# A change to a kernel

A Trainium2 kernel in Tile. Each change is traced through the code before it is run; then its result is given, and at the end why.

## The inputs

From the reference program:

~~~python
D_MODEL = 1024
BATCH = 1
SEQ = 512
DEPTH = 1
DEC_BATCH = 8
DEC_SEQ = 1
PAST_LEN = 1024
PAGE_SIZE = 128
N_HEADS = 8
HEAD_DIM = 64
D_ATTN = N_HEADS * HEAD_DIM
D_CONV = 512
CONV_W = 3
D_FF = -(-8 * D_MODEL // (3 * 256)) * 256
Q_BLOCK = 128
ALPHA = (2 * DEPTH) ** 0.25
BETA = (8 * DEPTH) ** -0.25
LN_EPS = 1e-5
SCALE = HEAD_DIM ** -0.5
OFF_Q = 0
OFF_K = OFF_Q + D_ATTN
OFF_V = OFF_K + D_ATTN
OFF_F = OFF_V + D_ATTN
OFF_H = OFF_F + N_HEADS
OFF_B = OFF_H + D_CONV
OFF_C = OFF_B + D_CONV
OFF_G = OFF_C + D_CONV
D_IN = OFF_G + 2 * D_MODEL
kernel_name = "fox_shortconv_gated_hybrid_step"
~~~

The reference program's inputs, by name, type and shape:

~~~text
x_prompt: float32 [1, 512, 1024]
x_sample: float32 [8, 1, 1024]
cache_k: float32 [1, 80, 128, 8, 64]
cache_v: float32 [1, 80, 128, 8, 64]
cache_logf: float32 [1, 80, 128, 8]
state_conv: float32 [1, 8, 2, 512]
page_table: int32 [8, 8]
w_in: float32 [1, 1024, 5128]
b_f: float32 [1, 8]
b_gate: float32 [1, 2048]
conv_w: float32 [1, 3, 512]
w_attn_proj: float32 [1, 512, 1024]
w_conv_proj: float32 [1, 512, 1024]
w_out: float32 [1, 1024, 1024]
ln1_g: float32 [1, 1024]
ln1_b: float32 [1, 1024]
w_gate_up: float32 [1, 1024, 5632]
w_down: float32 [1, 2816, 1024]
ln2_g: float32 [1, 1024]
ln2_b: float32 [1, 1024]
~~~

## The kernel

This version passes the check below.

~~~python
import heapq
import itertools
from contextlib import ExitStack
import numpy as np
import concourse.bass as bass
import concourse.tile as tile
from concourse import mybir
F32 = mybir.dt.float32
F32R = mybir.dt.float32r
I32 = mybir.dt.int32
AF = mybir.ActivationFunctionType
ALU = mybir.AluOpType
AX = mybir.AxisListType
P = 128
TP = 512
TS = 8
T = TP + TS
NA = T // 2
NH = 8
HD = 64
D = 1024
KD = D // P
DFF = 2816
KF = DFF // P
ALPHA = 2.0 ** 0.25
EPS = 1e-5
SCALE = HD ** -0.5
NPOOL = 80
ND = 4
NCH = HD // ND
NEG = -1.0e30
O0 = 512 - NA
BY_HAND = {mybir.EngineType.PE, mybir.EngineType.DVE, mybir.EngineType.Activation}
LAG = 1.2
STEP, LAG_T, LAG_V = 2.6, 5.0, 2.4
LAG_D, SLACK, RING = 9.0, 0.2, 6.4
NF1, NSP, NF2, NS2 = 2, 4, 5, 4
SEQ = "q0 f q1 k0 v0 q2 q3 k1 v1 c0 h0 k2 v2 b0 c1 h1 b1 k3 v3 c2 h2 b2 c3 h3 b3 g0 g1"
COUNT = itertools.count()
def r(ap):
    return ap.bitcast(F32)
class Vec:
    def __init__(self, s):
        self.s = s
    def __getattr__(self, name):
        f, s = getattr(self.s.nc.vector, name), self.s
        def call(out, *a, **k):
            n = 1
            for x in out.shape[1:]:
                n *= x
            rate = 6.4e-3 if name == "reciprocal" else 0.53e-3 if name == "tensor_scalar" else 1.05e-3
            s.dve = max(s.dve, s.pe) + 0.07 + n * rate
            return f(out, *a, **k)
        return call
class K:
    def __init__(self, tc, wpool, psum, plan):
        self.tc, self.nc, self.wpool, self.psum = tc, tc.nc, wpool, psum
        self.plan, self.raw, self.hl, self.kept = iter(plan), [], [], {}
        self.pe, self.dve, self.later, self.fill = 0.0, 0.0, [], []
        self.v, self.extra = Vec(self), 0.0
    def after(self, us, fn, *args, must=True):
        heapq.heappush(self.later, (self.pe + us, next(COUNT), must, fn, args))
    def chain(self, *steps, must=True):
        us = 0
        for dt, fn in steps:
            us += dt
            self.after(us, fn, must=must)
    def fire(self):
        _, _, _, fn, args = heapq.heappop(self.later)
        fn(*args)
    def run(self, us):
        end, self.extra = self.pe + us + self.extra, 0.0
        while self.later and self.later[0][0] <= end:
            self.pe = max(self.pe, self.later[0][0])
            self.fire()
        self.pe = max(self.pe, end)
        while self.fill and self.fill[0][0] <= self.pe and self.dve < self.pe + SLACK:
            self.fill.pop(0)[1]()
    def drain(self, every=False):
        while any(e[2] or every for e in self.later) or every and self.fill:
            if self.later and not (every and self.fill and self.fill[0][0] < self.later[0][0]):
                self.pe = max(self.pe, self.later[0][0])
                self.fire()
            else:
                self.fill.pop(0)[1]()
    def hi(self, hi, src):
        self.nc.scalar.copy(hi, src)
    def lo(self, lo, src, hi):
        self.v.tensor_tensor(lo, src, r(hi), ALU.subtract)
    def split(self, hi, lo, src, lag=LAG):
        self.hi(hi, src)
        self.after(lag, self.lo, lo, src, hi)
    def load(self):
        w = next(self.plan, None)
        if w is not None:
            n = w.shape[-1]
            t = self.wpool.tile([P, 1024], F32, tag="wr", bufs=3, name="wr")
            self.nc.sync.dma_start(t[:, :n], w)
            self.raw.append((t, n, w))
    def prepare(self):
        if not self.raw:
            return
        t, n, w = self.raw.pop(0)
        h, l = self.kept.get(id(w)) or [self.wpool.tile([P, 1024], F32R, tag=g, bufs=2, name=g) for g in ("wh", "wl")]
        cols = [slice(0, n // 2), slice(n // 2, n)]
        steps = [(self.hi, h[:, c], t[:, c]) for c in cols] + [(self.lo, l[:, c], t[:, c], h[:, c]) for c in cols]
        self.hl.append((h, l, w, steps))
    def weights(self, want, us):
        if not self.hl:
            self.prepare()
        h, l, w, steps = self.hl.pop(0)
        assert w is want
        while steps:
            self.step(steps)
        self.load()
        self.after(0.1 * us, self.next_split, us)
        return h, l
    def next_split(self, us):
        self.prepare()
        if self.hl:
            steps = self.hl[-1][3]
            for n in range(4):
                self.after(0.15 * us * n + (0.1 * us if n > 1 else 0), self.step, steps)
    def step(self, steps):
        if steps:
            fn, *args = steps.pop(0)
            fn(*args)
    def mm(self, outs, w, xh, xl, ks, off=0, start=True, stop=True):
        nc = self.nc
        wh, wl = w
        nk = len(ks)
        for n, k in enumerate(ks):
            c = off + n * P
            for p, (a, b) in enumerate(((wh, xh), (wh, xl), (wl, xh))):
                for ap, c0 in outs:
                    nc.tensor.matmul(ap, a[:, c:c + P], b[k][:, c0:c0 + ap.shape[-1]],
                                     start=start and n == 0 and p == 0, stop=stop and n == nk - 1 and p == 2)
            self.run(KT * len(outs))
    def ps_full(self):
        t = self.psum.tile([P, 1024], F32, tag="ps", bufs=2, name="ps")
        return t[:, O0:O0 + T], [(t[:, O0:512], 0), (t[:, 512:512 + T - NA], NA)]
    def ps_one(self):
        return self.psum.tile([P, 512], F32, tag="b1", bufs=4, name="b1")
KT = 0.333
class Norm:
    def __init__(self, s, c0, y, res, nf, pool, ones, gb, out):
        self.s, self.nc, self.c0, self.c = s, s.nc, c0, slice(c0, c0 + NA)
        self.y, self.res, self.nf, self.pool, self.ones, self.gb, self.out = y, res, nf, pool, ones, gb, out
    def t(self, name, bufs=2):
        return self.pool.tile([P, NA], F32, tag="ln" + name, bufs=bufs, name="ln" + name)
    def acc(self, m):
        nc, v, ym = self.nc, self.s.v, self.y[:, m, self.c]
        if m == 0:
            self.Q, self.E = self.t("Q"), ym
            nc.scalar.activation(self.Q, ym, AF.Square)
            return
        q = self.t("q")
        nc.scalar.activation(q, ym, AF.Square)
        if m == KD - 1:
            self.last = ym, q
            return
        self.s.after(LAG, v.tensor_tensor, self.Q, self.Q, q, ALU.add)
        e, self.E = self.E, self.t("E") if m == 1 else self.E
        v.tensor_tensor(self.E, e, ym, ALU.add)
    def add(self, m, ps):
        v, ym, nf = self.s.v, self.y[:, m, self.c], self.nf
        if m >= nf:
            v.tensor_tensor(ym, ym, ps, ALU.add)
            self.acc(m)
            return
        v.scalar_tensor_tensor(ym, self.res[:, m, self.c], ALPHA, ps, ALU.mult, ALU.add)
        if m == 0:
            self.S = ym
        else:
            p, self.S = self.S, self.t("S") if m == 1 else self.S
            v.tensor_tensor(self.S, p, ym, ALU.add)
    def shift(self):
        nc, nf = self.nc, self.nf
        sp = self.s.ps_one()[:, 0:NA]
        nc.tensor.matmul(sp, self.ones[:, 1, :], self.S, start=True, stop=True)
        self.sh = self.t("sh")
        nc.scalar.mul(self.sh, sp, 1.0 / (nf * P))
        for m in range(nf, KD):
            self.s.after(0.6 + 1.3 * (m - nf), self.ahead, m)
        self.s.after(0.9, self.first)
    def ahead(self, m):
        self.s.v.scalar_tensor_tensor(self.y[:, m, self.c], self.res[:, m, self.c], ALPHA, self.sh,
                                      ALU.mult, ALU.subtract)
    def first(self):
        for n in range(self.nf):
            y = self.y[:, n, self.c]
            self.s.v.tensor_tensor(y, y, self.sh, ALU.subtract)
            self.acc(n)
    def stats(self):
        nc = self.nc
        self.dl, self.v2 = self.s.ps_one()[:, 0:NA], self.s.ps_one()[:, 0:NA]
        for ap, parts in ((self.dl, (self.E, self.last[0])), (self.v2, (self.Q, self.last[1]))):
            for n, x in enumerate(parts):
                nc.tensor.matmul(ap, self.ones[:, 0, :], x, start=n == 0, stop=n == 1)
        self.var, self.rs, self.nd = self.t("var", 1), self.t("S"), self.t("sh")
        nc.scalar.activation(self.var, self.dl, AF.Square)
    def stats2(self):
        self.s.v.scalar_tensor_tensor(self.var, self.v2, EPS, self.var, ALU.add, ALU.subtract)
        self.nc.scalar.activation(self.var, self.var, AF.Sqrt)
    def stats3(self):
        self.s.v.reciprocal(self.rs, self.var)
        self.s.v.tensor_tensor(self.nd, self.dl, self.rs, ALU.mult)
    def finish(self, m, g=2):
        v = self.s.v
        rs, nd = (x.unsqueeze(1).to_broadcast([P, g, NA]) for x in (self.rs, self.nd))
        ym = self.y[:, m:m + g, self.c]
        v.tensor_tensor(ym, ym, rs, ALU.mult)
        v.tensor_tensor(ym, ym, nd, ALU.subtract)
        self.out(m, g, self.c, self.gb)
    def end(self, lag, step):
        self.s.chain((lag, self.stats), (0.5, self.stats2), (0.8, self.stats3))
        for n, m in enumerate(range(0, KD, 2)):
            self.s.after(lag + 1.4 + step * n, self.finish, m)
def build(ctx, tc, i, o):
    nc = tc.nc
    def W(n):
        return w_in[n]
    w_in = [i["w_in"][n] for n in range(40)]
    w_f = i["w_f"]
    w_pa, w_pc = ([i[n][m] for m in range(4)] for n in ("w_pa", "w_pc"))
    w_out = [i["w_out"][m] for m in range(KD)]
    w_gu = [i["w_gu"][m] for m in range(2 * KF)]
    cuts = ((0, 8), (8, 16), (16, 22))
    w_down = [[i["w_down"][m][:, a * P:b * P] for a, b in cuts] for m in range(KD)]
    Q, KK, V, HH, B, C, G = 0, 4, 8, 12, 16, 20, 24
    first = {"q": Q, "k": KK, "v": V, "h": HH, "b": B, "c": C, "g": G + KD}
    seq = [(n[0], int(n[1:] or 0)) for n in SEQ.split()]
    plan = [w_f if n == "f" else W(first[n] + j) for n, j in seq]
    early = sum(n == "g" for n, _ in seq)
    conv_out = []
    for m in range(early, KD):
        conv_out.append((m, [p for p in range(4) if 2 * p + 1 <= m and all(p not in c for _, c in conv_out)]))
        plan += [W(G + KD + m)] + [w_pc[p] for p in conv_out[-1][1]]
    plan += [W(G + m) for m in range(KD)] + w_pa + w_out
    plan += w_gu[:2 * NSP] + w_gu
    plan += [c for m in range(NF2) for c in w_down[m]]
    plan += [c for _ in range(2) for m in range(NF2, KD) for c in w_down[m]]
    const = ctx.enter_context(tc.tile_pool(name="const", bufs=1, side="left"))
    wpool = ctx.enter_context(tc.tile_pool(name="w", bufs=1, side="left"))
    psum = ctx.enter_context(tc.tile_pool(name="psum", bufs=1, space=bass.MemoryType.PSUM))
    dram = ctx.enter_context(tc.tile_pool(name="dram", bufs=1, space=bass.MemoryType.DRAM))
    s = K(tc, wpool, psum, plan)
    v = s.v
    full_us, half_us = 2 * KD * KT, KD * KT
    vec = const.tile([P, 64], F32, name="vec")
    ident = const.tile([P, P], F32, name="ident")
    ones = const.tile([P, 2, P], F32, name="ones")
    era1 = ExitStack()
    xp = era1.enter_context(tc.tile_pool(name="xp", bufs=1, side="right"))
    rawp = era1.enter_context(tc.tile_pool(name="rawp", bufs=1, side="right"))
    sgp = era1.enter_context(tc.tile_pool(name="sgp", bufs=1, side="right"))
    dec = era1.enter_context(tc.tile_pool(name="dec", bufs=1, side="right"))
    att_ctx = ExitStack()
    qp = att_ctx.enter_context(tc.tile_pool(name="qp", bufs=1, side="right"))
    xraw_ctx = ExitStack()
    xraw = xraw_ctx.enter_context(tc.tile_pool(name="xraw", bufs=1, side="right"))
    s.load()
    s.prepare()
    first_split = s.hl[0][3]
    s.step(first_split)
    xh, xl = [], []
    for k in range(KD):
        xr = xraw.tile([P, T], F32, name=f"xr{k}")
        nc.sync.dma_start(xr, i["xT"][:, k, :])
        h = xp.tile([P, T], F32R, name=f"xh{k}")
        l = xp.tile([P, T], F32R, name=f"xl{k}")
        s.hi(h, xr)
        if k == 0:
            s.step(first_split)
            s.step(first_split)
        s.lo(l, xr, h)
        if k == 1:
            s.step(first_split)
        xh.append(h)
        xl.append(l)
    s.load()
    s.dve = 0
    nc.gpsimd.dma_start(vec, i["vec"])
    nc.gpsimd.dma_start(ident, i["cst"][:, 0:P])
    cpad = P + TP
    nc.gpsimd.memset(ones[:, 0, :], 1.0 / D)
    nc.gpsimd.memset(ones[:, 1, :], 1.0)
    bg = vec[:, 0:16]
    cw = vec[:, 16:28]
    bf = vec[0:NH, 60:61]
    lng = vec[:, 28:60]
    def gb(n):
        return lambda m: [lng[:, (n + e) * KD + m:(n + e) * KD + m + 1] for e in range(2)]
    aT = rawp.tile([P, 4, T], F32, name="aT")
    cbT = rawp.tile([P, 4, T], F32, name="cbT")
    d_cst = dec.tile([P, 8], F32, name="d_cst")
    nc.gpsimd.dma_start(d_cst, i["cst"][:, cpad:cpad + 8])
    hcol, m0, mneg = d_cst[:, 0:1], d_cst[:, 1:2], d_cst[:, 2:3]
    pt = dec.tile([P, 4], I32, name="pt")
    nc.gpsimd.dma_start(pt, i["pt"])
    hc = dec.tile([P, NCH], I32, name="hc")
    nc.gpsimd.dma_start(hc, i["hc"])
    pts = dec.tile([P, 4], F32, name="pts")
    idx = dec.tile([P, 4, NCH], I32, name="idx")
    nc.gpsimd.tensor_scalar(pts, pt, float(NH * NCH), None, ALU.mult)
    for j in range(4):
        nc.gpsimd.tensor_scalar(idx[:, j, :], hc, pts[:, j:j + 1], None, ALU.add)
    lidx = dec.tile([P, 4], I32, name="lidx")
    nc.gpsimd.tensor_scalar(lidx, pt, 8.0, hcol, ALU.mult, ALU.add)
    lf = dec.tile([P, 512], F32, name="lf")
    for j in range(4):
        nc.gpsimd.indirect_dma_start(lf[:, j * P:(j + 1) * P], None, i["clf"],
                                     bass.IndirectOffsetOnAxis(lidx[:, j:j + 1], 0))
    def swap(src, name, n=1):
        t = dec.tile([P, n], F32, name=name)
        v.tensor_copy(t[0:64, :], src[64:128, :])
        v.tensor_copy(t[64:128, :], src[0:64, :])
        return t
    def expand(t, n, w):
        m = dram.tile([TS, NH * w], F32, name="m_" + t.name)
        nc.sync.dma_start(m, n)
        for half in range(2):
            nc.sync.dma_start(t[half * 64:half * 64 + 64, :], m.rearrange("b (h w) -> (b h) w", h=NH))
    def rows(t, src):
        ps = s.ps_one()
        for j in range(4):
            nc.tensor.transpose(ps[0:TS, j * P:(j + 1) * P], src[:, j, :], ident)
        n = dec.tile([TS, 512], F32, tag="nat", bufs=1, name="nat")
        v.tensor_copy(n, ps[0:TS, :])
        expand(t, n, HD)
    qd, kd, vd = (dec.tile([P, HD], F32, name=n) for n in ("qd", "kd", "vd"))
    qs, ks, vs = (dec.tile([P, 4, TS], F32, name=n) for n in ("qs", "ks", "vs"))
    lfn = dec.tile([P, 1], F32, name="lfn")
    logfs = dec.tile([NH, TS], F32, name="logfs")
    lfs = dec.tile([TS, NH], F32, name="lfs")
    qraw = qp.tile([P, 4, T], F32, name="qraw")
    xraw_ctx.close()
    att = att_ctx.enter_context(tc.tile_pool(name="att", bufs=1, side="right", reuse_waits="tile"))
    def proj(w):
        full, outs = s.ps_full()
        s.mm(outs, s.weights(w, full_us), xh, xl, range(KD))
        return full
    def query(j):
        nc.scalar.mul(qraw[:, j, :], proj(W(Q + j)), SCALE)
        s.after(LAG, v.tensor_copy, qs[:, j, :], qraw[:, j, TP:T])
    def forget(_):
        ps = proj(w_f)
        z, a, e, u, w1, w2 = (att.tile([NH, T], F32, tag=g, bufs=n, name="fz")
                              for g, n in (("sc", 4),) * 4 + (("cc", 1), ("cu", 1)))
        aux = [att.tile([NH, 2, TP], F32R, tag=g, bufs=2, name="aux") for g in ("pTh", "pTl", "pTh")]
        nc.gpsimd.memset(r(aux[1]), 1.0)
        nc.scalar.activation(z, ps[0:NH, :], AF.Identity, bias=bf)
        act = nc.scalar.activation
        logf, csum = a, e
        def one():
            v.scalar_tensor_tensor(a, z, -1.0, z, ALU.mult, ALU.max)
        def two():
            v.tensor_scalar(u, e, 1.0, None, ALU.add)
        def three():
            v.tensor_scalar(w2, u, -1.0, None, ALU.add)
            v.tensor_tensor(w2, e, w2, ALU.subtract)
        def four():
            v.tensor_tensor(w2, w2, u, ALU.mult)
            v.tensor_tensor(w1, w1, w2, ALU.add)
            v.scalar_tensor_tensor(logf, z, 0.0, w1, ALU.min, ALU.subtract)
            nc.sync.dma_start(o["logf"], logf)
            v.tensor_copy(logfs, logf[:, TP:T])
            v.tensor_tensor_scan(csum[:, 0:TP], ones[0:NH, 1, 0:1].to_broadcast([NH, TP]), logf[:, 0:TP], 0.0,
                                 ALU.mult, ALU.add)
            v.tensor_copy(aux[0][:, 0, :], csum[:, 0:TP])
        def five():
            v.tensor_tensor(aux[0][:, 1, :], csum[:, 0:TP], r(aux[0][:, 0, :]), ALU.subtract)
            v.tensor_scalar(aux[2], r(aux[0]), -1.0, None, ALU.mult)
            for n in range(3):
                nc.sync.dma_start(auxd[:, 2 * n:2 * n + 2, :], r(aux[n]))
        s.chain((1.0, one), (1.0, lambda: act(e, a, AF.Exp, scale=-1.0)), (1.0, two),
                (0.6, lambda: act(w1, u, AF.Ln)), (0.2, three),
                (0.8, lambda: act(u, w1, AF.Exp, scale=-1.0)), (1.0, four), (0.7, five), (4.0, forget_rows))
    auxd = dram.tile([NH, 6, TP], F32, name="auxd")
    def forget_rows():
        pz = s.ps_one()
        nc.tensor.transpose(pz[0:TS, 0:NH], logfs, ident[0:NH, 0:NH])
        v.tensor_copy(lfs, pz[0:TS, 0:NH])
        expand(lfn, lfs, 1)
    NB = 2
    Q2, QB, K2, KB = ([att.tile([P, 2, TP], F32R, name=f"{n}_{b}") for b in range(NB)] for n in ("Q2", "QB", "K2", "KB"))
    for b in range(NB):
        for t in (QB[b], KB[b]):
            nc.gpsimd.memset(r(t[0:64, 1, :]), 0.0)
    o2 = [(64, 0), (0, 1)]
    mask = att.tile([P, TP], F32, name="mask")
    nc.gpsimd.dma_start(mask, i["cst"][:, P:P + TP])
    V2 = att.tile([P, 4, NH, P], F32R, name="V2")
    def value(j):
        ps = proj(W(V + j))
        raw = att.tile([P, T], F32, tag="kvr", bufs=2, name="vraw")
        nc.scalar.copy(raw, ps)
        nc.sync.dma_start(o["vT"][:, j, :], raw)
        s.after(LAG, v.tensor_copy, vs[:, j, :], raw[:, TP:T])
        s.after(1.5, value_rows, j, raw)
    def value_rows(j, raw):
        tr = s.ps_one()
        for kb in range(4):
            nc.tensor.transpose(tr[:, kb * P:(kb + 1) * P], raw[:, kb * P:(kb + 1) * P], ident)
        s.extra += 0.24
        tv = tr.rearrange("p (k h d) -> p k h d", k=4, h=2)
        s.split(V2[:, :, 2 * j:2 * j + 2, 0:HD], V2[:, :, 2 * j:2 * j + 2, HD:P], tv)
    def key(j):
        b = j % NB
        ps = proj(W(KK + j))
        raw = att.tile([P, T], F32, tag="kvr", bufs=2, name="kraw")
        nc.scalar.copy(raw, ps)
        s.after(LAG, v.tensor_copy, ks[:, j, :], raw[:, TP:T])
        nc.sync.dma_start(o["kT"][:, j, :], raw)
        for hh in range(2):
            h = 2 * j + hh
            p0, sl = o2[hh]
            nc.sync.dma_start(r(QB[b][p0:p0 + 4, sl, :]), auxd[h, 0:4, :])
            nc.sync.dma_start(r(KB[b][p0:p0 + 4, sl, :]), auxd[h, 2:6, :])
            me = slice(hh * 64, hh * 64 + 64)
            ot = slice(64 - hh * 64, 128 - hh * 64)
            q, k = qraw[me, j, 0:TP], raw[me, 0:TP]
            at = 0.6 + 2.4 * hh
            s.after(at, s.split, Q2[b][me, hh, :], Q2[b][ot, hh, :], q)
            s.after(at + 0.6, s.split, K2[b][me, hh, :], KB[b][me, hh, :], k)
            s.after(at + 1.2, nc.scalar.copy, K2[b][ot, hh, :], k)
            s.after(at + 1.8, nc.scalar.copy, QB[b][me, hh, :], q)
    class Unit:
        def __init__(self, j, hh, g):
            self.j, self.hh, self.g, self.b = j, hh, g, j % NB
        def scores(self, e):
            b, hh, qb = self.b, self.hh, 2 * self.g + e
            if e == 0:
                self.h = att.tile([P, 4, 2 * P], F32R, tag="pTh", bufs=2, name="pTh")
                self.l = att.tile([P, 4, 2 * P], F32R, tag="pTl", bufs=2, name="pTl")
            kk = slice(0, 68) if hh == 0 else slice(0, P)
            n, q0 = (qb + 1) * P, qb * P
            sp = s.ps_one()
            nc.tensor.matmul(sp[:, :n], Q2[b][:, hh, q0:q0 + P], K2[b][:, hh, :n], start=True, stop=False)
            nc.tensor.matmul(sp[:, :n], QB[b][kk, hh, q0:q0 + P], KB[b][kk, hh, :n], start=False, stop=True)
            s.extra += n / 1200
            sc = att.tile([P, T], F32, tag="sc", bufs=4, name="sc")
            st = att.tile([P, 4], F32, tag="st", bufs=6, name="st")
            v.tensor_tensor_reduce(sc[:, :n], sp[:, :n], mask[:, TP - n:TP], -1.0, 3.0e38,
                                   ALU.add, ALU.min, st[:, 0:1])
            s.chain((0.4, lambda: nc.scalar.activation(sc[:, :n], sc[:, :n], AF.Exp, bias=st[:, 0:1], scale=-1.0,
                                                       accum_out=st[:, 1:2])),
                    (LAG, lambda: v.reciprocal(st[:, 2:3], st[:, 1:2])),
                    (0.1, lambda: nc.scalar.mul(sc[:, :n], sc[:, :n], st[:, 2:3])))
            s.after(LAG_T, self.turn, e, sc)
        def turn(self, e, sc):
            qb = 2 * self.g + e
            n = (qb + 1) * P
            tr = s.ps_one()
            for kb in range(qb + 1):
                nc.tensor.transpose(tr[:, kb * P:(kb + 1) * P], sc[:, kb * P:(kb + 1) * P], ident)
            s.extra += 0.06 * (qb + 1)
            tv = tr[:, :n].rearrange("p (k q) -> p k q", k=qb + 1)
            s.split(*(x[:, 0:qb + 1, e * P:(e + 1) * P] for x in (self.h, self.l)), tv)
            if e == 1:
                s.after(LAG_V, self.values)
        def values(self):
            j, hh, g = self.j, self.hh, self.g
            nk = 2 * g + 2
            pv = s.ps_one()
            for kb in range(nk):
                c0 = P if kb == nk - 1 else 0
                for n, pT in enumerate((self.h, self.l)):
                    nc.tensor.matmul(pv[:, c0:2 * P], V2[:, kb, 2 * j + hh, :], pT[:, kb, c0:],
                                     start=kb == 0 and n == 0, stop=kb == nk - 1 and n == 1)
            s.extra += 0.22 * nk
            tmp = att.tile([64, 2 * P], F32, tag="pvt", bufs=2, name="pvt")
            nc.scalar.copy(tmp, pv[64:128, 0:2 * P])
            s.after(0.8, v.tensor_tensor, aT[hh * 64:hh * 64 + 64, j, g * 2 * P:(g + 1) * 2 * P], pv[0:64, 0:2 * P],
                    tmp, ALU.add)
    free = [0.0]
    def attention(j):
        at = max(s.pe + 4.6, free[0])
        for n, (g, hh, e) in enumerate((g, hh, e) for g in range(2) for hh in range(2) for e in range(2)):
            if e == 0:
                u = Unit(j, hh, g)
            s.after(at - s.pe, u.scores, e)
            at += STEP
        free[0] = at
    cvo = rawp.tile([P, 4, 10], F32, name="cvo")
    stt = rawp.tile([P, 4, 2, TS], F32, name="stt")
    nc.gpsimd.dma_start(stt, i["st"])
    nc.sync.dma_start(o["cv1"], stt[:, :, 1, :])
    cc = {}
    def conv_c(j):
        c = att.tile([P, T], F32, tag="cc", bufs=1, name="cc")
        nc.scalar.copy(c, proj(W(C + j)))
        cc[j] = c
    def conv_h(j):
        w, c = cw[:, 3 * j:3 * j + 3], cc[j]
        ps = proj(W(HH + j))
        u = att.tile([P, T + 2], F32, tag="cu", bufs=1, name="cu")
        nc.gpsimd.memset(u[:, 0:2], 0.0)
        v.tensor_tensor(u[:, 2:], c, ps, ALU.mult)
        def taps():
            v.scalar_tensor_tensor(c[:, 0:TP], u[:, 1:TP + 1], w[:, 1:2], c[:, 0:TP], ALU.mult, ALU.add)
            v.tensor_scalar(c[:, TP:], stt[:, j, 0, :], w[:, 0:1], None, ALU.mult)
            v.scalar_tensor_tensor(c[:, TP:], stt[:, j, 1, :], w[:, 1:2], c[:, TP:], ALU.mult, ALU.add)
        def taps2():
            v.scalar_tensor_tensor(c[:, 0:TP], u[:, 2:TP + 2], w[:, 2:3], c[:, 0:TP], ALU.mult, ALU.add)
            v.scalar_tensor_tensor(c[:, TP:], u[:, TP + 2:], w[:, 2:3], c[:, TP:], ALU.mult, ALU.add)
            v.tensor_copy(cvo[:, j, :], u[:, TP:])
        s.chain((0.6, lambda: nc.scalar.mul(c[:, 0:TP], u[:, 0:TP], w[:, 0:1])), (LAG, taps), (0.7, taps2))
    def conv_b(j):
        v.tensor_tensor(cbT[:, j, :], cc[j], proj(W(B + j)), ALU.mult)
    acc = dec.tile([P, 516], F32, name="acc")
    av = acc[:, 0:512].rearrange("p (a k) -> p a k", a=4)
    jv = lf.rearrange("p (a k) -> p a k", a=4)
    oo = dec.tile([P, HD], F32, name="oo")
    ring = [0.0]
    def gather(c):
        src = i["ck"] if c < NCH else i["cvv"]
        t = dec.tile([P, 4, ND * P], F32, tag="kv", bufs=2, name="kv")
        for j in range(4):
            nc.gpsimd.indirect_dma_start(t[:, j, :], None, src,
                                         bass.IndirectOffsetOnAxis(idx[:, j, c % NCH:c % NCH + 1], 0))
        ring[0] = max(ring[0], s.pe) + RING
        for dd in range(ND):
            s.fill.append((ring[0] + 2.5, lambda dd=dd: work(c, dd, t)))
    def work(c, dd, t):
        d = c % NCH * ND + dd
        x = t[:, :, dd * P:(dd + 1) * P]
        if c >= NCH:
            v.tensor_tensor_reduce(jv, x, av, 1.0, 0.0, ALU.mult, ALU.add, oo[:, d:d + 1])
        elif d == 0:
            v.tensor_scalar(av, x, qd[:, 0:1], None, ALU.mult)
        else:
            v.scalar_tensor_tensor(av, x, qd[:, d:d + 1], av, ALU.mult, ALU.add)
        if dd == ND - 1:
            if c + 2 < 2 * NCH:
                gather(c + 2)
            if c == NCH - 1:
                decode_softmax()
            elif c == 2 * NCH - 1:
                decode_end()
    def decode_softmax():
        hold, s.fill = s.fill, []
        cs = lf
        v.tensor_tensor_scan(cs, ones[:, 1, 0:1].to_broadcast([P, 512]), lf, 0.0, ALU.mult, ALU.add)
        tsw = swap(cs[:, 511:512], "tsw")
        sm = dec.tile([P, 8], F32, name="sm")
        v.scalar_tensor_tensor(sm[:, 0:1], tsw, m0, cs[:, 511:512], ALU.mult, ALU.add)
        v.tensor_tensor(sm[:, 0:1], sm[:, 0:1], lfn, ALU.add)
        v.scalar_tensor_tensor(acc[:, 0:512], acc[:, 0:512], sm[:, 0:1], cs, ALU.add, ALU.subtract)
        def one():
            v.tensor_tensor_reduce(cs[:, 0:HD], qd, kd, 1.0, 0.0, ALU.mult, ALU.add, sm[:, 1:2])
            v.tensor_tensor(acc[:, 512:513], sm[:, 1:2], mneg, ALU.add)
            v.tensor_reduce(sm[:, 2:3], acc[:, 0:513], AX.X, ALU.max)
            xsw = swap(sm[:, 2:3], "xsw")
            v.tensor_tensor(sm[:, 3:4], sm[:, 2:3], xsw, ALU.max)
            v.tensor_scalar(sm[:, 3:4], sm[:, 3:4], -1.0, None, ALU.mult)
        def two():
            nc.scalar.activation(acc[:, 0:513], acc[:, 0:513], AF.Exp, bias=sm[:, 3:4], accum_out=sm[:, 4:5])
        def three():
            ssw = swap(sm[:, 4:5], "ssw")
            v.tensor_tensor(sm[:, 5:6], sm[:, 4:5], ssw, ALU.add)
            v.reciprocal(sm[:, 6:7], sm[:, 5:6])
            v.tensor_scalar(acc[:, 0:513], acc[:, 0:513], sm[:, 6:7], None, ALU.mult)
            s.fill += hold
        s.chain((1.2, one), (1.5, two), (1.8, three), must=False)
    def decode_end():
        v.scalar_tensor_tensor(oo, vd, acc[:, 512:513], oo, ALU.mult, ALU.add)
        ot = dec.tile([64, HD], F32, name="ot")
        v.tensor_copy(ot, oo[64:128, :])
        v.tensor_tensor(ot, ot, oo[0:64, :], ALU.add)
        s.after(1.0, decode_turn, ot, must=False)
    def decode_turn(ot):
        pz = s.ps_one()
        nc.tensor.transpose(pz[0:64, 0:64], ot, ident[0:64, 0:64])
        pv = pz[0:64, 0:64].rearrange("d (b j e) -> d j e b", b=TS, e=2)
        for hh in range(2):
            v.tensor_copy(aT[hh * 64:hh * 64 + 64, :, TP:T], pv[:, :, hh, :])
        for j in range(4):
            s.after(LAG + 0.7 * j, lambda j=j: s.split(ah[j], al[j], aT[:, j, :]), must=False)
    sgc = []
    def gate_early(m):
        sg = sgp.tile([P, T], F32, name=f"sge{m}")
        nc.scalar.activation(sg, proj(W(G + KD + m)), AF.Identity, bias=bg[:, KD + m:KD + m + 1])
        sgc.append(sg)
    done = set()
    for n, j in seq:
        {"q": query, "f": forget, "k": key, "v": value, "c": conv_c, "h": conv_h, "b": conv_b, "g": gate_early}[n](j)
        done.add((n, j))
        if n in "kv" and {("k", j), ("v", j)} <= done:
            attention(j)
        for name, t, x in (("q", qd, qs), ("k", kd, ks), ("v", vd, vs)):
            if n == name and all((n, m) in done for m in range(4)):
                s.after(3.3, rows, t, x)
        if n == "q" and all((n, m) in done for m in range(4)):
            s.after(1.0, gather, 0)
            s.after(1.0 + RING, gather, 1)
    s.drain()
    nc.sync.dma_start(o["cvu"], cvo)
    att_ctx.close()
    mp_ctx = ExitStack()
    mp = mp_ctx.enter_context(tc.tile_pool(name="mp", bufs=1, side="left", reuse_waits="tile"))
    hl = era1.enter_context(tc.tile_pool(name="hl", bufs=1, side="right", reuse_waits="tile"))
    mh = [mp.tile([P, T], F32R, name=f"mh{n}") for n in range(KD)]
    ml = [mp.tile([P, T], F32R, name=f"ml{n}") for n in range(KD)]
    mcp = era1.enter_context(tc.tile_pool(name="mcp", bufs=1, side="left", reuse_waits="tile"))
    mc = sgc + [mcp.tile([P, T], F32, name=f"mc{n}") for n in range(early, KD)]
    def hilo(nm):
        h = [hl.tile([P, T], F32R, name=f"{nm}h{n}") for n in range(4)]
        l = [hl.tile([P, T], F32R, name=f"{nm}l{n}") for n in range(4)]
        return h, l
    def gate(c):
        sg = hl.tile([P, T], F32, tag="sg", bufs=8, name="sg")
        nc.scalar.activation(sg, proj(W(G + c)), AF.Sigmoid, bias=bg[:, c:c + 1])
        return sg
    def branch(m, w, h, l):
        full, outs = s.ps_full()
        s.mm(outs, w, h, l, range(4), off=(m % 2) * 512)
        return full
    cbh, cbl = hilo("cb")
    ah, al = hilo("a")
    for j in range(4):
        s.after(0.8 * j, s.split, cbh[j], cbl[j], cbT[:, j, :])
    for m in range(early):
        s.after(4.0 + m, nc.scalar.activation, sgc[m], sgc[m], AF.Sigmoid)
    for m, pairs in conv_out:
        sgc.append(gate(KD + m))
        for p in pairs:
            w2 = s.weights(w_pc[p], full_us)
            for n in (2 * p, 2 * p + 1):
                v.tensor_tensor(mc[n], sgc[n], branch(n, w2, cbh, cbl), ALU.mult)
    sga = [gate(m) for m in range(KD)]
    s.drain(True)
    for m in range(KD):
        if m % 2 == 0:
            w2 = s.weights(w_pa[m // 2], full_us)
        v.tensor_tensor(sga[m], sga[m], branch(m, w2, ah, al), ALU.mult)
        v.tensor_tensor(mc[m], sga[m], mc[m], ALU.add)
        s.split(mh[m], ml[m], mc[m], 1.0)
    s.drain()
    era1.close()
    x1p = ctx.enter_context(tc.tile_pool(name="x1p", bufs=1, side="right", reuse_waits="tile"))
    x1 = x1p.tile([P, KD, T], F32, name="x1")
    x1h = x1p.tile([P, KD, T], F32R, name="x1h")
    x1l = x1p.tile([P, KD, T], F32R, name="x1l")
    halves = (0, NA)
    def tiles(x):
        return [x[:, k, :] for k in range(x.shape[1])]
    n1_ctx = ExitStack()
    n1 = n1_ctx.enter_context(tc.tile_pool(name="n1", bufs=1, side="left", reuse_waits="tile"))
    y = n1.tile([P, KD, T], F32, name="y")
    nc.sync.dma_start(y, i["xT"])
    def out1(m, g, c, gb):
        for k in range(m, m + g):
            gg, bb = gb(k)
            nc.scalar.activation(x1[:, k, c], y[:, k, c], AF.Identity, bias=bb, scale=gg)
        s.split(x1h[:, m:m + g, c], x1l[:, m:m + g, c], x1[:, m:m + g, c], 2.2)
    for m in range(NF1, KD):
        s.kept[id(w_out[m])] = [n1.tile([P, 1024], F32R, name=f"wo{z}{m}") for z in range(2)]
    la, lb = norms = [Norm(s, c0, y, y, NF1, n1, ones, gb(0), out1) for c0 in halves]
    for m in range(NF1):
        full, outs = s.ps_full()
        s.mm(outs, s.weights(w_out[m], full_us), mh, ml, range(KD))
        for n in norms:
            n.add(m, full[:, n.c])
    s.after(1.2, la.shift)
    s.after(3.4, lb.shift)
    for n in norms:
        for m in range(NF1, KD):
            if n is la:
                s.weights(w_out[m], half_us)
            ps = s.ps_one()[:, 0:NA]
            s.mm([(ps, n.c0)], s.kept[id(w_out[m])], mh, ml, range(KD))
            n.add(m, ps)
        n.end(1.7, 2.0)
    fe = ctx.enter_context(tc.tile_pool(name="fe", bufs=1, side="right", reuse_waits="tile"))
    x1hk, x1lk = tiles(x1h), tiles(x1l)
    fh, fl = [], []
    def ftiles(pool, n):
        fh.append(pool.tile([P, T], F32R, name=f"fh{n}"))
        fl.append(pool.tile([P, T], F32R, name=f"fl{n}"))
    def swiglu(n, c0, nn, half):
        sg = fe.tile([P, T], F32, tag="sl", bufs=2, name="sl")
        for g in range(2):
            if half:
                ps = s.ps_one()[:, 0:nn]
                outs = [(ps, c0)]
            else:
                ps, outs = s.ps_full()
            s.mm(outs, s.weights(w_gu[2 * n + g], half_us if half else full_us), x1hk, x1lk, range(KD))
            if g == 0:
                nc.scalar.activation(sg[:, 0:nn], ps, AF.Silu)
            else:
                v.tensor_tensor(sg[:, 0:nn], sg[:, 0:nn], ps, ALU.mult)
                s.split(fh[n][:, c0:c0 + nn], fl[n][:, c0:c0 + nn], sg[:, 0:nn])
    for n in range(NSP):
        ftiles(fe, n)
    for n in range(NSP):
        swiglu(n, 0, NA, True)
    s.drain()
    n1_ctx.close()
    mp_ctx.close()
    fp_ = ctx.enter_context(tc.tile_pool(name="fp", bufs=1, side="right", reuse_waits="tile"))
    for n in range(NSP):
        swiglu(n, NA, NA, True)
    for n in range(NSP, KF):
        ftiles(fp_, n)
        swiglu(n, 0, T, False)
    def down(m, outs):
        for q, (k0, k1) in enumerate(cuts):
            us = (k1 - k0) * KT * len(outs)
            s.mm(outs, s.weights(w_down[m][q], us), fh, fl, range(k0, k1), start=q == 0, stop=q == 2)
    n2 = ctx.enter_context(tc.tile_pool(name="n2", bufs=1, side="left", reuse_waits="tile"))
    y2 = n2.tile([P, KD, T], F32, name="y2")
    def out2(m, g, c, gb):
        for k in range(m, m + g):
            gg, bb = gb(k)
            t = y2[:, k, c]
            if k % 2:
                nc.scalar.activation(t, t, AF.Identity, bias=bb, scale=gg)
            else:
                v.tensor_scalar(t, t, gg, bb, ALU.mult, ALU.add)
        nc.sync.dma_start(o["yT"][:, m:m + g, c], y2[:, m:m + g, c])
    la, lb = norms = [Norm(s, c0, y2, x1, NS2, n2, ones, gb(2), out2) for c0 in halves]
    for m in range(NF2):
        full, outs = s.ps_full()
        down(m, outs)
        for n in norms:
            n.add(m, full[:, n.c])
        if m == NS2 - 1:
            s.after(2.0, la.shift)
            s.after(5.2, lb.shift)
    for n in norms:
        for m in range(NF2, KD):
            ps = s.ps_one()[:, 0:NA]
            down(m, [(ps, n.c0)])
            n.add(m, ps)
        n.end(1.7 if n is la else 0, 4.0)
    s.drain()
def kernel(x_prompt, x_sample, cache_k, cache_v, cache_logf, state_conv, page_table,
           w_in, b_f, b_gate, conv_w, w_attn_proj, w_conv_proj, w_out,
           ln1_g, ln1_b, w_gate_up, w_down, ln2_g, ln2_b):
    import concourse.bacc as bacc
    from concourse.bass_utils import run_bass_kernel_spmd
    def c(a):
        return np.ascontiguousarray(a)
    def wt(w, kt):
        n = w.shape[1] // P
        return c(w.reshape(kt, P, n, P).transpose(2, 1, 0, 3).reshape(n, P, kt * P))
    def fm(v):
        return v.reshape(-1, P).T
    x = np.concatenate([np.asarray(x_prompt)[0], np.asarray(x_sample)[:, 0]], axis=0)
    wi = np.asarray(w_in)[0]
    wg = np.asarray(w_gate_up)[0]
    a = {}
    a["xT"] = c(x.T.reshape(KD, P, T).transpose(1, 0, 2))
    a["w_in"] = wt(np.concatenate([wi[:, :1536], wi[:, 1544:]], axis=1), KD)
    a["w_f"] = wt(np.concatenate([wi[:, 1536:1544], np.zeros((D, P - NH), np.float32)], axis=1), KD)[0]
    a["w_pa"] = c(wt(np.asarray(w_attn_proj)[0], 4).reshape(4, 2, P, 512).transpose(0, 2, 1, 3).reshape(4, P, 1024))
    a["w_pc"] = c(wt(np.asarray(w_conv_proj)[0], 4).reshape(4, 2, P, 512).transpose(0, 2, 1, 3).reshape(4, P, 1024))
    a["w_out"] = wt(np.asarray(w_out)[0], KD)
    gu = wt(wg, KD)
    a["w_gu"] = c(np.stack([gu[:KF], gu[KF:]], axis=1).reshape(2 * KF, P, 1024))
    a["w_down"] = wt(np.asarray(w_down)[0], KF)
    vec = np.zeros((P, 64), np.float32)
    vec[:, 0:16] = fm(np.asarray(b_gate)[0])
    vec[:, 16:28] = np.asarray(conv_w)[0].reshape(3, 4, P).transpose(2, 1, 0).reshape(P, 12)
    for n, v in enumerate((ln1_g, ln1_b, ln2_g, ln2_b)):
        vec[:, 28 + 8 * n:36 + 8 * n] = fm(np.asarray(v)[0])
    vec[0:NH, 60] = np.asarray(b_f)[0]
    a["vec"] = vec
    a["st"] = c(np.asarray(state_conv)[0].transpose(2, 1, 0).reshape(4, P, 2, TS).transpose(1, 0, 2, 3))
    a["ck"] = c(np.asarray(cache_k)[0].transpose(0, 2, 3, 1).reshape(NPOOL * NH * HD // ND, ND * P))
    a["cvv"] = c(np.asarray(cache_v)[0].transpose(0, 2, 3, 1).reshape(NPOOL * NH * HD // ND, ND * P))
    a["clf"] = c(np.asarray(cache_logf)[0].transpose(0, 2, 1).reshape(NPOOL * NH, P))
    ptab = np.asarray(page_table).reshape(TS, 2, 4).transpose(1, 0, 2)
    a["pt"] = c(np.broadcast_to(ptab[:, :, None, :], (2, TS, NH, 4)).reshape(P, 4))
    hh = np.arange(P) % NH
    a["hc"] = c((hh[:, None] * NCH + np.arange(NCH)[None, :]).astype(np.int32))
    cst = np.zeros((P, P + TP + 8), np.float32)
    cst[:, 0:P] = np.eye(P)
    cst[:, P + 384:P + 512] = np.where(np.arange(P)[None, :] <= np.arange(P)[:, None], 0.0, NEG)
    cst[:, P + TP] = hh
    cst[0:64, P + TP + 1] = 1.0
    cst[0:64, P + TP + 2] = NEG
    a["cst"] = cst
    outs = {"yT": (P, KD, T), "kT": (P, 4, T), "vT": (P, 4, T), "logf": (NH, T), "cvu": (P, 4, 10), "cv1": (P, 4, TS)}
    nc = bacc.Bacc("TRN2", target_bir_lowering=False, num_devices=1)
    ia = {n: nc.dram_tensor(f"in_{n}", v.shape, mybir.dt.from_np(v.dtype), kind="ExternalInput").ap() for n, v in a.items()}
    oa = {n: nc.dram_tensor(f"out_{n}", v, F32, kind="ExternalOutput").ap() for n, v in outs.items()}
    with tile.TileContext(nc) as tc, tc.manual_schedule(engines=BY_HAND), ExitStack() as ctx:
        build(ctx, tc, ia, oa)
    res = run_bass_kernel_spmd(nc, [{f"in_{n}": v for n, v in a.items()}], core_ids=[0]).results[0]
    g = {n: np.asarray(res[f"out_{n}"]) for n in outs}
    y = g["yT"].transpose(2, 1, 0).reshape(T, D)
    kk, vv = (g[n].transpose(2, 1, 0).reshape(T, NH, HD) for n in ("kT", "vT"))
    lf = g["logf"].T
    cu = g["cvu"].transpose(2, 1, 0).reshape(10, 512)
    c1 = g["cv1"].transpose(2, 1, 0).reshape(TS, 512)
    return (c(y[None, :TP]), c(y[TP:, None]),
            c(kk[None, None, :TP]), c(vv[None, None, :TP]), c(lf[None, None, :TP]), c(cu[None, None, 0:2]),
            c(kk[None, TP:, None]), c(vv[None, TP:, None]), c(lf[None, TP:, None]),
            c(np.stack([c1, cu[2:]], axis=1)[None]))
~~~

## The check

Each version is built for the chip and then run in the instruction-level simulator with its race detector on. The run must end, and the outputs must be finite and agree with the reference within bounds. A version can fail by a data race, a semaphore race, a deadlock, NaN or inf, wrong values, a read of memory that it has not written, or a refusal by the build. The simulator fills memory that was never written with NaN and refuses most reads of bytes that still belong to an earlier tile. Tile gives a tile its slot at its first write; tiles of one tag take their slots in the order in which the code first writes them, while other ready work may be reordered; a deadlock over slots is found when the kernel is built.

## Change 1, to the kernel above

~~~diff
--- before.py
+++ after.py
@@ -31,10 +31,12 @@
 NEG = -1.0e30
 O0 = 512 - NA
 BY_HAND = {mybir.EngineType.PE, mybir.EngineType.DVE, mybir.EngineType.Activation}
+LAG_D, LAG_A, LAG_O = 3.5, 0.7, 1.5
 LAG = 1.2
-STEP, LAG_T, LAG_V = 2.6, 5.0, 2.4
-LAG_D, SLACK, RING = 9.0, 0.2, 6.4
+STEP, LAG_T, LAG_V = 2.8, 6.0, 3.6
+LAG_X, LAG_S, SLACK, RING = 2.5, 2.4, 0.4, 4.4
 NF1, NSP, NF2, NS2 = 2, 4, 5, 4
+SPLIT_AT = 0.0, 0.1, 0.25, 0.4
 SEQ = "q0 f q1 k0 v0 q2 q3 k1 v1 c0 h0 k2 v2 b0 c1 h1 b1 k3 v3 c2 h2 b2 c3 h3 b3 g0 g1"
 COUNT = itertools.count()
 def r(ap):
@@ -57,7 +59,7 @@
         self.tc, self.nc, self.wpool, self.psum = tc, tc.nc, wpool, psum
         self.plan, self.raw, self.hl, self.kept = iter(plan), [], [], {}
         self.pe, self.dve, self.later, self.fill = 0.0, 0.0, [], []
-        self.v, self.extra = Vec(self), 0.0
+        self.v, self.extra, self.squares = Vec(self), 0.0, 0
     def after(self, us, fn, *args, must=True):
         heapq.heappush(self.later, (self.pe + us, next(COUNT), must, fn, args))
     def chain(self, *steps, must=True):
@@ -83,6 +85,11 @@
                 self.fire()
             else:
                 self.fill.pop(0)[1]()
+    def spare(self, us, fn, *args):
+        self.fill.append((self.pe + us, lambda: fn(*args)))
+    def flush(self, until=lambda: False):
+        while self.fill and not until():
+            self.fill.pop(0)[1]()
     def hi(self, hi, src):
         self.nc.scalar.copy(hi, src)
     def lo(self, lo, src, hi):
@@ -113,14 +120,14 @@
         while steps:
             self.step(steps)
         self.load()
-        self.after(0.1 * us, self.next_split, us)
+        self.after(0.05 * us, self.next_split, us)
         return h, l
     def next_split(self, us):
         self.prepare()
         if self.hl:
             steps = self.hl[-1][3]
-            for n in range(4):
-                self.after(0.15 * us * n + (0.1 * us if n > 1 else 0), self.step, steps)
+            for at in SPLIT_AT:
+                self.after(at * us, self.step, steps)
     def step(self, steps):
         if steps:
             fn, *args = steps.pop(0)
@@ -149,22 +156,31 @@
     def t(self, name, bufs=2):
         return self.pool.tile([P, NA], F32, tag="ln" + name, bufs=bufs, name="ln" + name)
     def acc(self, m):
-        nc, v, ym = self.nc, self.s.v, self.y[:, m, self.c]
+        s, ym = self.s, self.y[:, m, self.c]
         if m == 0:
-            self.Q, self.E = self.t("Q"), ym
-            nc.scalar.activation(self.Q, ym, AF.Square)
-            return
-        q = self.t("q")
-        nc.scalar.activation(q, ym, AF.Square)
-        if m == KD - 1:
-            self.last = ym, q
-            return
-        self.s.after(LAG, v.tensor_tensor, self.Q, self.Q, q, ALU.add)
-        e, self.E = self.E, self.t("E") if m == 1 else self.E
-        v.tensor_tensor(self.E, e, ym, ALU.add)
+            self.E = ym
+        elif m < KD - 1:
+            e, self.E = self.E, self.t("E") if m == 1 else self.E
+            s.spare(0, s.v.tensor_tensor, self.E, e, ym, ALU.add)
+        s.after(LAG_A, self.square, m, ym)
+    def square(self, m, ym):
+        s = self.s
+        if m in (0, KD - 1):
+            q = self.t("Q" if m == 0 else "last")
+            self.Q, self.last = (q, None) if m == 0 else (self.Q, (ym, q))
+        else:
+            s.flush(lambda: s.squares < 3)
+            q = self.t("q", 3)
+            s.squares += 1
+            s.spare(LAG, self.add_square, q)
+        self.nc.scalar.activation(q, ym, AF.Square)
+    def add_square(self, q):
+        self.s.v.tensor_tensor(self.Q, self.Q, q, ALU.add)
+        self.s.squares -= 1
     def add(self, m, ps):
         v, ym, nf = self.s.v, self.y[:, m, self.c], self.nf
         if m >= nf:
+            self.s.flush(lambda: self.ready > m)
             v.tensor_tensor(ym, ym, ps, ALU.add)
             self.acc(m)
             return
@@ -174,29 +190,31 @@
         else:
             p, self.S = self.S, self.t("S") if m == 1 else self.S
             v.tensor_tensor(self.S, p, ym, ALU.add)
-    def shift(self):
+    def shift(self, order):
         nc, nf = self.nc, self.nf
         sp = self.s.ps_one()[:, 0:NA]
         nc.tensor.matmul(sp, self.ones[:, 1, :], self.S, start=True, stop=True)
+        self.s.extra += 0.43
         self.sh = self.t("sh")
         nc.scalar.mul(self.sh, sp, 1.0 / (nf * P))
-        for m in range(nf, KD):
-            self.s.after(0.6 + 1.3 * (m - nf), self.ahead, m)
-        self.s.after(0.9, self.first)
+        self.ready = nf
+        for m in order:
+            self.s.spare(1.0, self.first if m < nf else self.ahead, m)
     def ahead(self, m):
         self.s.v.scalar_tensor_tensor(self.y[:, m, self.c], self.res[:, m, self.c], ALPHA, self.sh,
                                       ALU.mult, ALU.subtract)
-    def first(self):
-        for n in range(self.nf):
-            y = self.y[:, n, self.c]
-            self.s.v.tensor_tensor(y, y, self.sh, ALU.subtract)
-            self.acc(n)
+        self.ready = m + 1
+    def first(self, m):
+        y = self.y[:, m, self.c]
+        self.s.v.tensor_tensor(y, y, self.sh, ALU.subtract)
+        self.acc(m)
     def stats(self):
         nc = self.nc
         self.dl, self.v2 = self.s.ps_one()[:, 0:NA], self.s.ps_one()[:, 0:NA]
         for ap, parts in ((self.dl, (self.E, self.last[0])), (self.v2, (self.Q, self.last[1]))):
             for n, x in enumerate(parts):
                 nc.tensor.matmul(ap, self.ones[:, 0, :], x, start=n == 0, stop=n == 1)
+        self.s.extra += 1.74
         self.var, self.rs, self.nd = self.t("var", 1), self.t("S"), self.t("sh")
         nc.scalar.activation(self.var, self.dl, AF.Square)
     def stats2(self):
@@ -211,11 +229,16 @@
         ym = self.y[:, m:m + g, self.c]
         v.tensor_tensor(ym, ym, rs, ALU.mult)
         v.tensor_tensor(ym, ym, nd, ALU.subtract)
-        self.out(m, g, self.c, self.gb)
+        self.s.after(LAG_O, self.out, m, g, self.c, self.gb)
     def end(self, lag, step):
-        self.s.chain((lag, self.stats), (0.5, self.stats2), (0.8, self.stats3))
+        s = self.s
+        s.after(lag - 0.1, s.flush)
+        s.chain((lag, self.stats), (LAG_S, self.stats2), (0.9, self.stats3))
         for n, m in enumerate(range(0, KD, 2)):
-            self.s.after(lag + 1.4 + step * n, self.finish, m)
+            if step:
+                s.after(lag + LAG_S + 1.0 + step * n, self.finish, m)
+            else:
+                s.after(lag + LAG_S + 1.0, s.spare, 0, self.finish, m)
 def build(ctx, tc, i, o):
     nc = tc.nc
     def W(n):
@@ -397,7 +420,7 @@
         nc.scalar.copy(raw, ps)
         nc.sync.dma_start(o["vT"][:, j, :], raw)
         s.after(LAG, v.tensor_copy, vs[:, j, :], raw[:, TP:T])
-        s.after(1.5, value_rows, j, raw)
+        s.after(3.0, value_rows, j, raw)
     def value_rows(j, raw):
         tr = s.ps_one()
         for kb in range(4):
@@ -443,10 +466,10 @@
             st = att.tile([P, 4], F32, tag="st", bufs=6, name="st")
             v.tensor_tensor_reduce(sc[:, :n], sp[:, :n], mask[:, TP - n:TP], -1.0, 3.0e38,
                                    ALU.add, ALU.min, st[:, 0:1])
-            s.chain((0.4, lambda: nc.scalar.activation(sc[:, :n], sc[:, :n], AF.Exp, bias=st[:, 0:1], scale=-1.0,
+            s.chain((LAG_A, lambda: nc.scalar.activation(sc[:, :n], sc[:, :n], AF.Exp, bias=st[:, 0:1], scale=-1.0,
                                                        accum_out=st[:, 1:2])),
                     (LAG, lambda: v.reciprocal(st[:, 2:3], st[:, 1:2])),
-                    (0.1, lambda: nc.scalar.mul(sc[:, :n], sc[:, :n], st[:, 2:3])))
+                    (0.4, lambda: nc.scalar.mul(sc[:, :n], sc[:, :n], st[:, 2:3])))
             s.after(LAG_T, self.turn, e, sc)
         def turn(self, e, sc):
             qb = 2 * self.g + e
@@ -505,7 +528,7 @@
             v.scalar_tensor_tensor(c[:, 0:TP], u[:, 2:TP + 2], w[:, 2:3], c[:, 0:TP], ALU.mult, ALU.add)
             v.scalar_tensor_tensor(c[:, TP:], u[:, TP + 2:], w[:, 2:3], c[:, TP:], ALU.mult, ALU.add)
             v.tensor_copy(cvo[:, j, :], u[:, TP:])
-        s.chain((0.6, lambda: nc.scalar.mul(c[:, 0:TP], u[:, 0:TP], w[:, 0:1])), (LAG, taps), (0.7, taps2))
+        s.chain((LAG_A, lambda: nc.scalar.mul(c[:, 0:TP], u[:, 0:TP], w[:, 0:1])), (LAG, taps), (0.7, taps2))
     def conv_b(j):
         v.tensor_tensor(cbT[:, j, :], cc[j], proj(W(B + j)), ALU.mult)
     acc = dec.tile([P, 516], F32, name="acc")
@@ -521,7 +544,7 @@
                                          bass.IndirectOffsetOnAxis(idx[:, j, c % NCH:c % NCH + 1], 0))
         ring[0] = max(ring[0], s.pe) + RING
         for dd in range(ND):
-            s.fill.append((ring[0] + 2.5, lambda dd=dd: work(c, dd, t)))
+            s.fill.append((ring[0] + LAG_D, lambda dd=dd: work(c, dd, t)))
     def work(c, dd, t):
         d = c % NCH * ND + dd
         x = t[:, :, dd * P:(dd + 1) * P]
@@ -562,7 +585,7 @@
             v.reciprocal(sm[:, 6:7], sm[:, 5:6])
             v.tensor_scalar(acc[:, 0:513], acc[:, 0:513], sm[:, 6:7], None, ALU.mult)
             s.fill += hold
-        s.chain((1.2, one), (1.5, two), (1.8, three), must=False)
+        s.chain((1.2, one), (LAG_X, two), (2.0, three), must=False)
     def decode_end():
         v.scalar_tensor_tensor(oo, vd, acc[:, 512:513], oo, ALU.mult, ALU.add)
         ot = dec.tile([64, HD], F32, name="ot")
@@ -635,7 +658,7 @@
             w2 = s.weights(w_pa[m // 2], full_us)
         v.tensor_tensor(sga[m], sga[m], branch(m, w2, ah, al), ALU.mult)
         v.tensor_tensor(mc[m], sga[m], mc[m], ALU.add)
-        s.split(mh[m], ml[m], mc[m], 1.0)
+        s.after(2 * LAG_A, s.split, mh[m], ml[m], mc[m])
     s.drain()
     era1.close()
     x1p = ctx.enter_context(tc.tile_pool(name="x1p", bufs=1, side="right", reuse_waits="tile"))
@@ -647,23 +670,25 @@
         return [x[:, k, :] for k in range(x.shape[1])]
     n1_ctx = ExitStack()
     n1 = n1_ctx.enter_context(tc.tile_pool(name="n1", bufs=1, side="left", reuse_waits="tile"))
-    y = n1.tile([P, KD, T], F32, name="y")
-    nc.sync.dma_start(y, i["xT"])
+    with tc.high_priority(150):
+        for n in range(0, KD, 2):
+            nc.sync.dma_start(x1[:, n:n + 2, :], i["xT"][:, n:n + 2, :])
     def out1(m, g, c, gb):
         for k in range(m, m + g):
             gg, bb = gb(k)
-            nc.scalar.activation(x1[:, k, c], y[:, k, c], AF.Identity, bias=bb, scale=gg)
+            nc.scalar.activation(x1[:, k, c], x1[:, k, c], AF.Identity, bias=bb, scale=gg)
         s.split(x1h[:, m:m + g, c], x1l[:, m:m + g, c], x1[:, m:m + g, c], 2.2)
     for m in range(NF1, KD):
         s.kept[id(w_out[m])] = [n1.tile([P, 1024], F32R, name=f"wo{z}{m}") for z in range(2)]
-    la, lb = norms = [Norm(s, c0, y, y, NF1, n1, ones, gb(0), out1) for c0 in halves]
+    la, lb = norms = [Norm(s, c0, x1, x1, NF1, n1, ones, gb(0), out1) for c0 in halves]
     for m in range(NF1):
         full, outs = s.ps_full()
         s.mm(outs, s.weights(w_out[m], full_us), mh, ml, range(KD))
         for n in norms:
             n.add(m, full[:, n.c])
-    s.after(1.2, la.shift)
-    s.after(3.4, lb.shift)
+    order = [NF1, 0, *range(1, NF1), *range(NF1 + 1, KD)]
+    s.after(1.2, la.shift, order)
+    s.after(3.4, lb.shift, order)
     for n in norms:
         for m in range(NF1, KD):
             if n is la:
@@ -671,7 +696,7 @@
             ps = s.ps_one()[:, 0:NA]
             s.mm([(ps, n.c0)], s.kept[id(w_out[m])], mh, ml, range(KD))
             n.add(m, ps)
-        n.end(1.7, 2.0)
+        n.end(1.7, 2.0 if n is la else 0)
     fe = ctx.enter_context(tc.tile_pool(name="fe", bufs=1, side="right", reuse_waits="tile"))
     x1hk, x1lk = tiles(x1h), tiles(x1l)
     fh, fl = [], []
@@ -691,12 +716,12 @@
                 nc.scalar.activation(sg[:, 0:nn], ps, AF.Silu)
             else:
                 v.tensor_tensor(sg[:, 0:nn], sg[:, 0:nn], ps, ALU.mult)
-                s.split(fh[n][:, c0:c0 + nn], fl[n][:, c0:c0 + nn], sg[:, 0:nn])
+                s.after(LAG_A, s.split, fh[n][:, c0:c0 + nn], fl[n][:, c0:c0 + nn], sg[:, 0:nn])
     for n in range(NSP):
         ftiles(fe, n)
     for n in range(NSP):
         swiglu(n, 0, NA, True)
-    s.drain()
+    s.drain(True)
     n1_ctx.close()
     mp_ctx.close()
     fp_ = ctx.enter_context(tc.tile_pool(name="fp", bufs=1, side="right", reuse_waits="tile"))
@@ -727,15 +752,15 @@
         for n in norms:
             n.add(m, full[:, n.c])
         if m == NS2 - 1:
-            s.after(2.0, la.shift)
-            s.after(5.2, lb.shift)
+            s.after(2.0, la.shift, range(KD))
+            s.after(3.0, lb.shift, range(KD))
     for n in norms:
         for m in range(NF2, KD):
             ps = s.ps_one()[:, 0:NA]
             down(m, [(ps, n.c0)])
             n.add(m, ps)
-        n.end(1.7 if n is la else 0, 4.0)
-    s.drain()
+        n.end(1.7 if n is la else 0.9, 4.0)
+    s.drain(True)
 def kernel(x_prompt, x_sample, cache_k, cache_v, cache_logf, state_conv, page_table,
            w_in, b_f, b_gate, conv_w, w_attn_proj, w_conv_proj, w_out,
            ln1_g, ln1_b, w_gate_up, w_down, ln2_g, ln2_b):
~~~

### Trace

1. The diff, in order.
   - Constants: new `LAG_A`, `LAG_O`, `LAG_X`, `LAG_S` and `SPLIT_AT`. `STEP`, `LAG_T`, `LAG_V` and `SLACK` grow, `RING` is 4.4, and `LAG_D` is now used in `gather`.
   - `K`: counter `squares`, deferred `spare`, forced `flush`; weight splits start at other times.
   - `Norm`: `acc` defers E sums and squares. Tag `lnq` gets 3 slots, `lnlast` is new, `add` flushes on `ready`, `shift` takes an order, `finish` delays `out`, and `end` flushes.
   - Attention, conv and decode: lags only.
   - `mh/ml` split is delayed.
   - First norm: `y` goes. `x1` is loaded by four DMAs and serves as both y and res.
   - `swiglu` split is delayed, two drains become `drain(True)`, and the second norm's shift times and end lag change.

2. Who sets `self.ready` before `add(m)` reads it? `la.shift` is queued 1.2 after m=1 of the first norm. The m=2 matmuls take eight runs of 0.333, so shift fires in run 4, before `n.add(2, ps)`. In the second norm shift comes at 2.0 and 3.0, within a down projection of 14.6. Closed.

3. Can `acc(2)` run before `first(0)` or `first(1)`? `order` is 2, 0, 1, 3 and so on. The flush `self.ready > m` is satisfied by `ahead(2)` alone. Without `first(0)`, E would not exist; without `first(1)`, E would still be `ym` of block 0 and be overwritten.
   - Work from pe=0 at the end of m=1. NA=260, so a DVE op costs 0.07+0.273=0.343.
   - m=1 leaves four ops: dve=1.372. The weight lo parts at 0.799 and 1.199 cost 0.608 each: dve=2.588.
   - Shift fires at 1.2, and its spares are due at 2.2. Runs end at 0.333, 0.666, 0.999, 1.332, then 2.095 (extra 0.43), 2.428, 2.761, 3.094.
   - At 2.428: 2.588<2.828 pops `ahead(2)`, dve 2.931. At 2.761: below 3.161, pops `first(0)`, dve 3.274. At 3.094: below 3.494, pops `first(1)`.
   - Then `n.add(2)` runs. E is the tile made at m=1, and its sum precedes block 2's in the FIFO list. It holds with 0.22 to spare, and the arithmetic is fixed in Python.

4. Same question for `lb`. `la.end` queues `s.flush` at 1.6, inside lb's m=2 matmuls of 2.66. `lb.shift` fired at 3.4, during la's m=3, so its spares are all issued before `lb.add(2)`. In the second norm the order is `range(KD)` and nf=4: `ahead(4)` stands behind all four firsts, so the flush for m=4 issues them.

5. Are E, Q and last complete at `stats`? `square(7)` comes 0.7 after the last add, flush at 1.6, stats at 1.7. For the last `lb.end` these are 0.7, 0.8 and 0.9. `square(7)` appends no spare, and block 7 enters as `self.last`. `square(0)` precedes all `add_square` calls by time. Ordered.

6. Can `lnq` run out? `square` flushes until `squares < 3`, then counts up; `add_square` counts down after issuing the read. At most three unread q tiles exist for three slots. lnS is written la.S, lb.S, la.rs, lb.rs. la.S was last read by the shift matmul. la.nd takes la.sh's slot after the flush issued `ahead(7)`. No cycle.

7. PSUM tag b1, four slots. la's `dl` and `v2` are taken at 1.7 in lb's m=2, and `stats3` reads `dl` at 5.0. Later m tiles take the following slots, with the read of each issued right after its matmuls. `dl`'s slot is wanted again about two m later, after 5.0. In attention, scores fall at 0, turns at 6.0 and values 3.6 later, with period 2.8. A turn's bank is held 1.2 by its lo, too short for four further allocations. Clear.

8. Longer `STEP`: does `key(2)` overwrite `Q2[0]` before the scores of j=0? Those start 4.6 after v0 and end at 24.2. k2 ends seven projections (37.3) later. For j=1 and k3 it is about 53 against thirteen projections (69 and up). The `sc` tag lives 6.0 out of 4×2.8. Unharmed.

9. Faster `RING`: `decode_softmax` reads `kd`, whose `rows` come 3.3 after k3. From the end of q3, k3 is eleven projections (58.7) plus attention extras near 17, so `kd` is written near 79. Chunk c+2 is gathered only after chunk c is worked. Even with an idle DVE, ring(c) grows by about 9.7 per two chunks, so chunk 15 ends near 83 and `one` reads `kd` at about 84. Weight, attention and conv work also share the modelled DVE, and `self.dve < self.pe + SLACK` pushes decode later. `qd` is written at 3.3, the first work comes at 8.9. `kd` comes first, though by lags alone.

10. In-place `x1`. `add` for m<nf writes res·ALPHA+ps over itself, elementwise; `ahead` does the same, once per block. `out1` reads and writes the same columns on ACT. la's last lo falls near 14.8 after `la.end`, before lb's matmuls (16 plus 1.74) end, so `swiglu` on columns 0:NA sees written `x1h/x1l`. lb's finishes are spares, queued at 5.1 after stats3 at 5.0; `drain(True)` issues them before n1 closes and before columns NA: are read.

11. The `x1` DMAs at priority 150 on the sync queue: might they wait for era1 memory ahead of weights era1 needs? `x1` is in `x1p`, which begins the right side, on the `xh/xl` space, last read by the last gate, and on part of `rawp`'s. The pool has `reuse_waits="tile"`, and Tile allocates slots from what is released as it schedules. No printed line forces the loads ahead of those weights. This is the least visible point.

12. Space in the FFN phase: const 1792, weights 28672, y2 16640, 14 norm tiles of 1056 (padded) = 14784, x1p 49920, fe 20800, fp 74880. The sum is 207488 against about 208 KiB, which the Trainium skill's SBUF page gives as usable. It fits. n1 lost `y` and shrank.

13. Delayed splits: `mh/ml` are drained before `era1.close()`. fh[21] is split at 0.7+1.2, and the first down cuts last longer. The `sl` slots are reread well within two allocations.

14. Weighing: no certain fault appeared. The riskiest new access is `acc(2)` reading `self.E`, closed by the run at 3.094 that pops `first(1)`. Next are `kd` by lag and the prioritised `x1` load. The forecast is a pass.

Verdict before the run: it passes the check (chance of passing: 77 in 100).

### Result

The version passed the check.

## Why change 1 passed

A near version deadlocked:

~~~text
DeadlockException: Deadlock detected!
Tile lnq_4997 (needed by I-4998, InstActivation from kernel.py::165) is waiting for a slot of tag 'lnq' (without tag= or offset=, a tile's tag is its name) of pool 'n1' (bufs=4); all of that tag's slots are held by lnq_4881, lnq_4918, lnq_4957, lnq_4971.
Tile wr_5323 (needed by I-5324, InstDMACopy from kernel.py::105) is waiting for a slot of tag 'wr' (without tag= or offset=, a tile's tag is its name) of pool 'w' (bufs=3); all of that tag's slots are held by wr_4959, wr_4999, wr_5275.
If the tiles on a line above must be live at the same time, raise bufs= for their tag or give some of them another tag.
[cut]
~~~

From that version to this one (the hunks that bear on the fault; 7 others are left out):

~~~diff
--- before.py
+++ after.py
@@ -60,5 +60,5 @@
         self.plan, self.raw, self.hl, self.kept = iter(plan), [], [], {}
         self.pe, self.dve, self.later, self.fill = 0.0, 0.0, [], []
-        self.v, self.extra = Vec(self), 0.0
+        self.v, self.extra, self.squares = Vec(self), 0.0, 0
     def after(self, us, fn, *args, must=True):
         heapq.heappush(self.later, (self.pe + us, next(COUNT), must, fn, args))
@@ -157,17 +157,25 @@
         return self.pool.tile([P, NA], F32, tag="ln" + name, bufs=bufs, name="ln" + name)
     def acc(self, m):
-        nc, s, ym = self.nc, self.s, self.y[:, m, self.c]
+        s, ym = self.s, self.y[:, m, self.c]
         if m == 0:
-            self.Q, self.E = self.t("Q"), ym
-            nc.scalar.activation(self.Q, ym, AF.Square)
-            return
-        q = self.t("q", 4)
-        nc.scalar.activation(q, ym, AF.Square)
-        if m == KD - 1:
-            self.last = ym, q
-            return
-        e, self.E = self.E, self.t("E") if m == 1 else self.E
-        s.spare(0, s.v.tensor_tensor, self.E, e, ym, ALU.add)
-        s.spare(LAG, s.v.tensor_tensor, self.Q, self.Q, q, ALU.add)
+            self.E = ym
+        elif m < KD - 1:
+            e, self.E = self.E, self.t("E") if m == 1 else self.E
+            s.spare(0, s.v.tensor_tensor, self.E, e, ym, ALU.add)
+        s.after(LAG_A, self.square, m, ym)
+    def square(self, m, ym):
+        s = self.s
+        if m in (0, KD - 1):
+            q = self.t("Q" if m == 0 else "last")
+            self.Q, self.last = (q, None) if m == 0 else (self.Q, (ym, q))
+        else:
+            s.flush(lambda: s.squares < 3)
+            q = self.t("q", 3)
+            s.squares += 1
+            s.spare(LAG, self.add_square, q)
+        self.nc.scalar.activation(q, ym, AF.Square)
+    def add_square(self, q):
+        self.s.v.tensor_tensor(self.Q, self.Q, q, ALU.add)
+        self.s.squares -= 1
     def add(self, m, ps):
         v, ym, nf = self.s.v, self.y[:, m, self.c], self.nf
~~~

The change could most easily have broken at tag `lnq`. Squares are written on ACT, while the add that reads each one of blocks 1 to 6 waits in `s.fill` until modelled DVE time allows it or a flush or a full drain forces it.

The near version had `q = self.t("q", 4)`, an immediate Square, and `s.spare(LAG, s.v.tensor_tensor, self.Q, self.Q, q, ALU.add)`, with no printed line bounding the number of unread tiles. Its message fits: `lnq_4997`, needed by activation I-4998, waits while four `lnq` tiles hold all four of that tag's slots in `n1`. Likely an add that would free one stood later in the hand-ordered stream, behind work depending on I-4998. The message does not name that add. The `wr` line is likely a consequence, since weight splitting also uses ACT.

Here `s.flush(lambda: s.squares < 3)` issues pending adds before a fourth unread tile is made. `squares` rises with each tile, falls in `add_square`, and is shared by both norms, so three slots suffice. Block 7's square now has its own tag, `lnlast`.

The kernel before the change queued each add with `after(LAG, ...)`, which time alone fires.

The deciding rule, which the message fits: a slot frees only after its tile's readers, so under a hand-set order those must not stand behind work that depends on the next write of that slot.

On a chip. No chip run of this version is shown, and a pass in the simulator leaves that open.

The trace in hindsight. Step 6 decided it: the counter and the flush bound unread squares to three.

False numbers, both harmless. Step 8: "For j=1 and k3 it is about 53"; the last j=1 scores fall at 27.0 + 19.6 = 46.6 after v0, extras aside (53 is near their turn). Step 9: "eleven projections (58.7)"; 11 × 5.328 = 58.6.

Step 9 rests on a guess ("extras near 17") and step 11 on unprinted builder behaviour. The result settles both for the build and simulator: `kd` was written before its read, and the prioritised `x1` loads made no cycle. Step 14 named `self.E`, `kd` and the `x1` load as the risks and left out `lnq`, where the near version broke.

To carry over. When a hand-ordered kernel moves the last read of a rotating tile into a deferred list, check that something issues those reads before the next write needs the slot, counting unread tiles against `bufs` across all users of the tag.
